# A change to a kernel

A Trainium2 kernel in raw Bass. Each change is traced through the code before it is run; then its result is given, and at the end why.

## The inputs

From the reference program:

~~~python
D_MODEL = 1024
BATCH = 1
SEQ = 1024
DEPTH = 2
GRID_W = 64
Q_BLOCK = 128
HEAD_DIM = 64
N_HEADS_A = 8
N_KV_A = 2
N_HEADS_B = 4
MLA_Q_RANK = 192
MLA_KV_RANK = 128
MLA_NOPE = 64
MLA_ROPE = 32
MLA_V = 64
N_HEADS_C = 4
DIFF_QK = 32
DIFF_V = 64
D_FF = 2816
CONV_W = 3
ROPE_BASE = 10000.0
EPS = 1e-6
A_WIDTH = N_HEADS_A * HEAD_DIM + 2 * N_KV_A * HEAD_DIM
B_WIDTH = MLA_Q_RANK + MLA_KV_RANK + MLA_ROPE
C_WIDTH = 2 * N_HEADS_C * 2 * DIFF_QK + N_HEADS_C * DIFF_V
IN_WIDTH = A_WIDTH + B_WIDTH + C_WIDTH
MIX_WIDTH = N_HEADS_A * HEAD_DIM + N_HEADS_B * MLA_V + N_HEADS_C * DIFF_V
kernel_name = 'hybrid_parallel_heads_encoder'
_drawn_inputs = setup_inputs
def setup_inputs(seed: int = 0) -> dict:
    key = jax.random.key(seed)
    ks = jax.random.split(key, 21)
    def nrm(k, shape, scale):
        return scale * jax.random.normal(k, shape, jnp.float32)
    def gain(k, shape):
        return 1.0 + 0.02 * jax.random.normal(k, shape, jnp.float32)
    L = DEPTH
    return dict(
        x=jax.random.normal(ks[0], (BATCH, SEQ, D_MODEL), jnp.float32),
        norm_attn=gain(ks[1], (L, D_MODEL)),
        w_in=nrm(ks[2], (L, D_MODEL, IN_WIDTH), D_MODEL ** -0.5),
        q_norm_a=gain(ks[3], (L, HEAD_DIM)),
        k_norm_a=gain(ks[4], (L, HEAD_DIM)),
        q_a_norm_b=gain(ks[5], (L, MLA_Q_RANK)),
        w_uq_b=nrm(ks[6], (L, MLA_Q_RANK, N_HEADS_B * (MLA_NOPE + MLA_ROPE)), MLA_Q_RANK ** -0.5),
        kv_a_norm_b=gain(ks[7], (L, MLA_KV_RANK)),
        w_ukv_b=nrm(ks[8], (L, MLA_KV_RANK, N_HEADS_B * (MLA_NOPE + MLA_V)), MLA_KV_RANK ** -0.5),
        lambda_q1_c=nrm(ks[9], (L, DIFF_QK), 0.1),
        lambda_k1_c=nrm(ks[10], (L, DIFF_QK), 0.1),
        lambda_q2_c=nrm(ks[11], (L, DIFF_QK), 0.1),
        lambda_k2_c=nrm(ks[12], (L, DIFF_QK), 0.1),
        subln_c=gain(ks[13], (L, DIFF_V)),
        w_out=nrm(ks[14], (L, MIX_WIDTH, D_MODEL), MIX_WIDTH ** -0.5),
        norm_ffn=gain(ks[15], (L, D_MODEL)),
        w_up=nrm(ks[16], (L, D_MODEL, 2 * D_FF), D_MODEL ** -0.5),
        conv_w=nrm(ks[17], (L, CONV_W, 2 * D_FF), CONV_W ** -0.5),
        conv_b=nrm(ks[18], (L, 2 * D_FF), 0.01),
        w_down=nrm(ks[19], (L, D_FF, D_MODEL), D_FF ** -0.5),
        final_norm=gain(ks[20], (D_MODEL,)),
    )
def setup_inputs(seed=0):
    import zlib
    import numpy as np
    out = dict(_drawn_inputs(seed))
    spreads = {}
    factors = {'norm_attn': 2.745,
     'q_norm_a': 8.0,
     'k_norm_a': 8.0,
     'q_a_norm_b': 8.0,
     'kv_a_norm_b': 8.0,
     'lambda_q1_c': 4.842,
     'lambda_k1_c': 8.0,
     'subln_c': 5.061,
     'norm_ffn': 2.681,
     'conv_b': 5.476,
     'final_norm': 2.952}
    for name, (base, spread) in spreads.items():
        noise = np.random.default_rng([zlib.crc32(name.encode()), seed]).standard_normal(out[name].shape)
        drawn = base * np.exp(spread * noise) if base else spread * noise
        out[name] = __import__('jax').numpy.asarray(drawn.astype(out[name].dtype))
    for name, factor in factors.items():
        out[name] = (out[name] * factor).astype(out[name].dtype)
    return out
~~~

## The kernel

This version passes the check below. Parts that the changes do not touch are left out, as marked.

~~~python
from contextlib import ExitStack
import numpy as np
import concourse.bass as bass
from concourse import mybir
F32 = mybir.dt.float32
F32R = mybir.dt.float32r
F16 = mybir.dt.float16
ALU = mybir.AluOpType
ACT = mybir.ActivationFunctionType
AX = mybir.AxisListType
P = 128
L, T, D = 2, 1024, 1024
KT = D // P
TT = T // P
HALF = 512
# ... lines 16 to 20 left out
FT = FF // P
# ... lines 22 to 55 left out
V_CONV = V_LAM + 4 * CQK
V_LI = V_CONV + 4 * 2 * FT
VW = V_LI + 2
C_ID, C_ONE, C_BLK, C_SC, C_EPS = 0, P, 2 * P, 3 * P, 3 * P + 4
# ... lines 60 to 88 left out
def build(nc, x_in, first_gain, w_in, w_uq, w_ukv, w_out, w_up, w_down, vecs, consts, dist, rope_a, rope_b, out):
# ... lines 90 to 95 left out
    v_d, vc_d = dram("v_d", (2, T, (NKV + NB) * HD)), dram("vc_d", (T, NC * HD))
    x_d = dram("x_d", (KT, P, T))
    ctx = ExitStack()
    with ctx:
        def sb(stack, name, shape, dt=F32):
            return stack.enter_context(nc.sbuf_tensor(name, shape, dt))
# ... lines 102 to 107 stand in the diff
        ident, ones, blk = cst[:, C_ID:C_ID + P], cst[:, C_ONE:C_ONE + P], cst[:, C_BLK:C_BLK + P]
        eps = cst[:, C_EPS:C_EPS + 1]
        ph13 = ExitStack()
        xT, rstd = sb(ph13, "xT", [P, KT, T]), sb(ph13, "rstd", [P, T])
        ph1 = ExitStack()
        ra, rb_ = sb(ph1, "ra", [P, 2, T]), sb(ph1, "rb_", [P, 2, T])
        z, sq, r = sb(ph1, "z", [P, 2, T]), sb(ph1, "sq", [P, T]), sb(ph1, "r", [P, T])
        e = sb(ph1, "e", [P, 2, T])
        rg = sb(ph1, "rg", [P, 4, T], F32R)
        ch, cl = sb(ph1, "ch", [P, 3, T], F32R), sb(ph1, "cl", [P, 3, T], F32R)
        wqh, wql = sb(ph1, "wqh", [P, 2, 384], F32R), sb(ph1, "wql", [P, 2, 384], F32R)
        wkh, wkl = sb(ph1, "wkh", [P, 512], F32R), sb(ph1, "wkl", [P, 512], F32R)
        ph1.close()
        ph3 = ExitStack()
        w1h, w1l = sb(ph3, "w1h", [P, 2 * KT * P], F32R), sb(ph3, "w1l", [P, 2 * KT * P], F32R)
        draw = sb(ph3, "draw", [P, 2, D])
        dnh, dnl = sb(ph3, "dnh", [P, 2, D], F32R), sb(ph3, "dnl", [P, 2, D], F32R)
        ah, al = sb(ph3, "ah", [P, QUAD, T], F32R), sb(ph3, "al", [P, QUAD, T], F32R)
        u, cv = sb(ph3, "u", [P, 2, T + 2]), sb(ph3, "cv", [P, 2, T])
        sq3 = sb(ph3, "sq3", [P, T])
# ... lines 128 to 130 left out
        xr = sb(ring_stack, "xr", [P, 2 * (SLOTS - 2), T], F32R)
        ring_stack.close()
        ckv, swap = xT[:, KT - 1, :], xT[:, KT - 2, :]
        ph2 = ExitStack()
        stack = [[sb(ph2, f"stack{p}{s}", [P, T], F32R) for s in range(4)] for p in range(2)]
        nrm, osum = sb(ph2, "nrm", [P, HALF]), sb(ph2, "osum", [P, HALF])
        pth, ptl = sb(ph2, "pth", [P, NPT, HALF], F32R), sb(ph2, "ptl", [P, NPT, HALF], F32R)
        prob1a = sb(ph2, "prob1a", [P, 2, T])
        vst1 = sb(ph2, "vst1", [P, TT, P], F32R)
        dtab = sb(ph2, "dtab", [P, DW + P], F16)
        ptf = sb(ph2, "ptf", [P, NPT, HALF])
        vfull0 = sb(ph2, "vfull0", [P, TT, P])
        prob1b = sb(ph2, "prob1b", [P, 2, T])
        vfull = [vfull0, sb(ph2, "vfull1", [P, TT, P])]
        prob = sb(ph2, "prob", [P, 2, 4, T])
        vst = [sb(ph2, "vst0", [P, TT, P], F32R), vst1]
        nmx = sb(ph2, "nmx", [P, 2, 8])
        dinv = sb(ph2, "dinv", [P, 4])
        croot, cinv = sb(ph2, "croot", [P, 4 * TT]), sb(ph2, "cinv", [P, 4 * TT])
        rsum, rinv = sb(ph2, "rsum", [P, 2, 8]), sb(ph2, "rinv", [P, 2, 8])
        ph2.close()
        ps = ctx.enter_context(nc.psum_tensor("ps", [P, 8, HALF], F32))
        def sem(name):
# ... lines 154 to 162 stand in the diff
        sq_ready, sq_free, job_ready, job_free = sem("sq_ready"), sem("sq_free"), sem("job_ready"), sem("job_free")
        r_free, latent_ready, out_ready = sem("r_free"), sem("latent_ready"), sem("out_ready")
        roped, split_hi, split_lo, ring_stored = sem("roped"), sem("split_hi"), sem("split_lo"), [sem(f"ring_stored{i}") for i in range(SLOTS)]
        x_stored, rope_loaded = sem("x_stored"), sem("rope_loaded")
        stack_full, v_full = [sem("stack_full0"), sem("stack_full1")], [sem("v_full0"), sem("v_full1")]
        dtab_loaded = sem("dtab_loaded")
        scores_done, max_done, exp_done, mixed = sem("scores_done"), sem("max_done"), sem("exp_done"), sem("mixed")
        trans_done, pt_hi, pt_lo, av_done = sem("trans_done"), sem("pt_hi"), sem("pt_lo"), sem("av_done")
        ratio_done, map_scaled, mixed_first, dinv_done, norm_done, norm_copied, part_copied, o_read, o_ready, mix_hi, mix_lo = (
            sem(n) for n in ("ratio_done", "map_scaled", "mixed_first", "dinv_done", "norm_done", "norm_copied", "part_copied", "o_read", "o_ready", "mix_hi", "mix_lo"))
        lam_exp = sem("lam_exp")
        up_full, up_hi, up_lo, dn_full, dn_hi, dn_lo = (sem(n) for n in ("up_full", "up_hi", "up_lo", "dn_full", "dn_hi", "dn_lo"))
        out_full = [sem("out_full0"), sem("out_full1")]
        x_back = [sem(f"x_back{t}") for t in range(KT)]
        c_summed, c_squared, c_stat, c_root, c_inverted, c_repeated, c_spread, c_normed, c_hi, c_lo = (
            sem(n) for n in ("c_summed", "c_squared", "c_stat", "c_root", "c_inverted", "c_repeated", "c_spread", "c_normed", "c_hi", "c_lo"))
        op_done, stat_done, root_done, rstd_done = sem("op_done"), sem("stat_done"), sem("root_done"), sem("rstd_done")
        up_done, u_ready, tap_mid, conv_done, silu_done, prod_done, a_hi, a_lo = (
            sem(n) for n in ("up_done", "u_ready", "tap_mid", "conv_done", "silu_done", "prod_done", "a_hi", "a_lo"))
        down_done, y_done = sem("down_done"), sem("y_done")
        fin_ready, fin_trans, fin_copied, out_stored = sem("fin_ready"), sem("fin_trans"), sem("fin_copied"), [sem(f"out_stored{i}") for i in range(4)]
        def settle(eng):
            eng.sem_inc(settled[eng.engine.name], 1)
# ... lines 186 to 223 left out
        READY = [x for x in JOB_LIST if x[0] not in ("scq", "sckv", "sa")]
        NR = len(READY)
        def ready_no(kind, a):
            return READY.index((kind, a))
        def item_no(t):
            return ITEMS.index(t)
        stage = [z[:, 0, :], z[:, 1, :], e[:, 0, :], e[:, 1, :], ra[:, 0, :], ra[:, 1, :], rb_[:, 0, :], rb_[:, 1, :]]
        def out_slot(t):
# ... lines 232 to 237 stand in the diff
        LOADED0, VALUES0 = {}, {}
        for hh in range(0, NB + NC + NA, 2):
            g = HEADS[hh][0]
            LOADED0.setdefault(g, LOADED[0])
            VALUES0.setdefault(g, VALUES[0])
# ... lines 243 to 300 left out
        def mix_at(t_, x):
            p0, c0 = HD * x["par"], x["half"] * HALF
            return t_[p0:p0 + HD, bass.ds(x["tile"], 1), c0:c0 + HALF].rearrange("p a n -> p (a n)")
        block = ctx.enter_context(nc.Block())
        @block.sync
        def _(sp):
# ... lines 307 to 313 stand in the diff
                    sp.wait_ge(w_lo, l * NI + n - 1)
                    settle(sp)
                it, w, full = ITEMS[n], wslot(wraw, n % 2), wraw_full[n % 2]
                if it == "uq":
                    sp.dma_start(w[:, 0:384], w_uq[bass.ds(row, 1), 0:P, :].rearrange("a p n -> p (a n)")).then_inc(full, 16)
                    sp.dma_start(w[0:QR - P, 384:768], w_uq[bass.ds(row, 1), P:QR, :].rearrange("a p n -> p (a n)")).then_inc(full, 16)
                elif it == "ukv":
# ... lines 321 to 323 left out
            for n in range(4):
                raw_load(0, n, wait=n >= 2)
            meet(sp, 0, 0)
            for l in range(L):
                sp.dma_start(vec[:, :], vecs[bass.ds(l, 1), :, :].rearrange("a p n -> p (a n)")).then_inc(vec_loaded, 16)
# ... lines 329 to 331 left out
                sp.dma_start(x_d.rearrange("k p t -> p k t"), xT[:, :, :]).then_inc(x_stored, 16)
                def store_event(kind, a):
                    n = event_no(kind, a)
                    stored = ring_stored[SLOT_OF[n]]
                    if (kind, a) in WHOLE:
                        sp.wait_ge(job_free, l * len(FREED) + free_no(kind, a))
                        i = [t for t in range(NT) if TILES[t][0] == "vc"].index(a)
                        sp.dma_start(vc_d.rearrange("(m p) c -> p m c", p=P)[:, :, i * P:(i + 1) * P],
                                     ring(kind, a, 0).bitcast(F32).rearrange("p (m c) -> p m c", m=TT)).then_inc(stored, 16)
                        return
                    for s, ready in enumerate((split_hi, split_lo)):
                        sp.wait_ge(ready, l * len(SPLITS) + split_no(kind, a))
                        src = ring(kind, a, s).bitcast(F32)
                        if kind in ("tr", "tv"):
                            c0 = 0 if kind == "tv" else (1 + a) * P
                            sp.dma_start(v_d[s].rearrange("(m p) c -> p m c", p=P)[:, :, c0:c0 + P],
                                         src.rearrange("p (m c) -> p m c", m=TT)).then_inc(stored, 16)
                        elif kind == "uq":
                            dst = qr_d[s] if a == 0 else qn_d[s, (a - 1) * P:a * P, :]
                            sp.dma_start(dst, src).then_inc(stored, 16)
                        elif kind == "ukv":
                            sp.dma_start(kn_d[s, a * P:(a + 1) * P, :], src).then_inc(stored, 16)
                        elif kind == "kr":
                            sp.dma_start(kr_d[s], src[KR0:KR1, :]).then_inc(stored, 16)
                        else:
# ... lines 357 to 359 left out
                            sp.dma_start(dst[s, i * P:(i + 1) * P, :], src).then_inc(stored, 16)
# ... lines 361 to 448 left out
                for t in range(KT):
                    sp.dma_start(xT[:, t, :], x_d[t]).then_inc(x_back[t], 16)
# ... lines 451 to 464 left out
                for n in range(4):
                    raw_load(l + 1, n, wait=n >= 2, row=(l + 1) % L)
                meet(sp, l, 1)
                settle(sp)
            for t in range(KT):
                sp.wait_ge(fin_copied, t + 1)
                sp.dma_start(out.rearrange("(m p) d -> p m d", p=P)[:, :, t * P:(t + 1) * P],
                             out_slot(t).rearrange("p (m d) -> p m d", m=TT)).then_inc(out_stored[t % 4], 16)
# ... lines 473 to 475 left out
        def _(pool):
            def add_squares(n0, s0, sq_bufs):
                for t in range(1, KT):
                    pool.wait_ge(x_squared, n0 + t + 1)
                    if t > 1:
                        pool.wait_ge(sq_added, s0 + t - 1)
                    pool.tensor_tensor(rstd[:, :], rstd[:, :], sq_bufs[t % len(sq_bufs)], ALU.add).then_inc(sq_added, 1)
            def lo_item(l, n):
                it, w = ITEMS[n], wslot(wraw, n % 2)
                pool.wait_ge(w_hi, l * NI + n + 1)
                if it == "uq":
                    pool.tensor_tensor(wql[:, 0, :], w[:, 0:384], wqh[:, 0, :].bitcast(F32), ALU.subtract)
                    pool.tensor_tensor(wql[0:64, 1, :], w[0:64, 384:768], wqh[0:64, 1, :].bitcast(F32), ALU.subtract).then_inc(w_lo, 1)
                elif it == "ukv":
                    pool.tensor_tensor(wkl[:, :], w[:, 0:512], wkh[:, :].bitcast(F32), ALU.subtract).then_inc(w_lo, 1)
                else:
# ... lines 492 to 498 stand in the diff
                    lo_item(l, n)
                def scale_output(x):
                    rows = slice(HD * x["par"], HD * x["par"] + HD)
                    if x["group"] == "C":
                        return
                    pool.wait_ge(o_read, l * NAB + x["ab"] + 1 + O_CREDIT)
                    pool.wait_ge(norm_copied, l * NU + x["u"] + 1 + N_CREDIT)
                    pool.tensor_tensor(osum[rows, :], osum[rows, :], nrm[rows, :], ALU.mult).then_inc(o_ready, 1)
                    pool.wait_ge(o_ready, l * NU + x["u"] + 1 + O_CREDIT)
                def lo_mix(x):
                    rows = slice(HD * x["par"], HD * x["par"] + HD)
                    pool.wait_ge(mix_hi, l * NU + x["u"] + 1)
                    pool.tensor_tensor(mix_at(xgl, x), osum[rows, :], mix_at(xgh, x).bitcast(F32), ALU.subtract).then_inc(mix_lo, 1)
                    pool.wait_ge(mix_lo, l * NU + x["u"] + 1 + MIX_CREDIT)
                def mix_maps(x, q):
# ... lines 514 to 516 left out
                    pool.tensor_scalar(second_map(q), second_map(q), rinv[:, b, 2 * q + 1:2 * q + 2], None, ALU.mult).then_inc(map_scaled, 1)
# ... lines 518 to 520 left out
                def sum_c():
                    for c in range(2):
                        pool.tensor_tensor(prob1a[:, c, :], xgh[:, 6 + c, :].bitcast(F32), xgl[:, 6 + c, :].bitcast(F32), ALU.add).then_inc(c_summed, 1)
# ... lines 524 to 536 left out
                def lo_out(t):
                    pool.wait_ge(up_hi, l * (KT + FT) + t + 1)
                    pool.tensor_tensor(wslot(w0l, t % 2), wslot(wraw, t % 2), wslot(w0h, t % 2).bitcast(F32), ALU.subtract).then_inc(up_lo, 1)
# ... lines 540 to 547 left out
                def lo_up(f, par):
                    pool.wait_ge(up_hi, l * (KT + FT) + KT + f + 1)
                    pool.tensor_tensor(up_weights(par)[1][:, :], wraw[:, :], up_weights(par)[0][:, :].bitcast(F32), ALU.subtract).then_inc(up_lo, 1)
                def lo_down(g):
                    pool.wait_ge(dn_hi, l * GROUPS + g + 1)
                    pool.tensor_tensor(dnl[:, :, :], draw[:, :, :], dnh[:, :, :].bitcast(F32), ALU.subtract).then_inc(dn_lo, 1)
                def add_square(t):
                    pool.wait_ge(x_squared, l * 16 + 8 + t + 1)
                    if t > 1:
                        pool.wait_ge(sq_added, l * 14 + 7 + t - 1)
                    pool.tensor_tensor(rstd[:, :], rstd[:, :], sq3[:, :], ALU.add).then_inc(sq_added, 1)
# ... lines 559 to 569 left out
                add_squares(l * 16 + 16, l * 14 + 14, [cv[:, 0, :], cv[:, 1, :]])
                meet(pool, l, 1)
        @block.scalar
        def _(act):
            def gained(t, gain, final):
                act.wait_ge(*final)
                act.activation(xgh[:, t, :], xT[:, t, :], ACT.Identity, scale=gain[:, t:t + 1]).then_inc(xg_hi, 1)
            def square(t, final, s0, *bufs):
                act.wait_ge(*final)
                if t > len(bufs):
                    act.wait_ge(sq_added, s0 + t - len(bufs))
                act.activation(rstd[:, :] if t == 0 else bufs[t % len(bufs)], xT[:, t, :], ACT.Square).then_inc(x_squared, 1)
            def hi_item(l, n, wait=True):
                it, w = ITEMS[n], wslot(wraw, n % 2)
                act.wait_ge(wraw_full[n % 2], (l * RAWS[n % 2] + raw_dmas(n)) * 16)
                if it == "uq":
                    act.activation(wqh[:, 0, :], w[:, 0:384], ACT.Copy)
                    act.activation(wqh[0:64, 1, :], w[0:64, 384:768], ACT.Copy).then_inc(w_hi, 1)
                elif it == "ukv":
                    act.activation(wkh[:, :], w[:, 0:512], ACT.Copy).then_inc(w_hi, 1)
                else:
# ... lines 591 to 602 stand in the diff
                    act.activation(two(dst), ps[:, 4 + 2 * (j % 2):6 + 2 * (j % 2), :], ACT.Sqrt, bias=bias, scale=scale).then_inc(job_free, 1)
                def ring_free(kind, a):
                    n = event_no(kind, a)
                    before = [m for m in range(n) if SLOT_OF[m] == SLOT_OF[n]]
                    if before:
                        act.wait_ge(ring_stored[SLOT_OF[n]], (l * RINGS[SLOT_OF[n]] + ring_dmas(before[-1])) * 16)
                    elif SLOT_OF[n] >= 2:
                        act.wait_ge(x_stored, l * 16 + 16)
                def hi_event(kind, a):
                    rows = slice(0, P)
                    if kind == "uq":
                        act.wait_ge(roped, l + 1)
                        src = e[:, 0, :]
                    elif kind == "kr":
                        act.wait_ge(out_ready, l * len(OUTS) + out_no(a))
                        src, rows = e[:, 1, :], slice(KR0, KR1)
                    else:
                        src = z[:, a % 2, :]
# ... lines 621 to 625 left out
                    act.activation(ring(kind, a, 0)[rows, :], src[rows, :], ACT.Copy).then_inc(split_hi, 1)
                def job(kind, a):
                    j = job_no(kind, a)
                    if kind in ("scq", "sckv", "sa"):
                        act.wait_ge(sq_free, l * len(SQUARED) + {"scq": 2, "sckv": 3}.get(kind) if kind != "sa" else l * len(SQUARED) + SQUARED.index(a) + 1)
# ... lines 631 to 637 stand in the diff
                            act.wait_ge(latent_ready, l * 2 + 1)
                        elif kind == "sa" and a == A_TILES[0]:
                            act.wait_ge(latent_ready, l * 2 + 2)
                        elif kind == "sa":
                            act.wait_ge(out_ready, l * len(OUTS) + out_no(a) - 1)
                        if kind == "sa" and TILES[a][0] == "aq":
                            root(j, r[:, :], 1.0, cst[:, C_EPS + 1:C_EPS + 2])
                            return
                        root(j, r[:, :], {"sx": 1.0 / D, "scq": 1.0 / QR, "sckv": 1.0 / KVR, "sa": 1.0 / HD}[kind])
                    elif kind == "uq" and a == 0:
                        act.activation(two(e[:, 0, :]), src, ACT.Copy, scale=SCALE_B).then_inc(job_free, 1)
                    elif kind == "uq":
                        ring_free(kind, a)
                        act.activation(two(ring(kind, a, 0)), src, ACT.Copy, scale=SCALE_B).then_inc(split_hi, 1)
                    elif kind == "ukv" and a < 2:
                        ring_free(kind, a)
                        act.activation(two(ring(kind, a, 0)), src, ACT.Copy).then_inc(split_hi, 1)
                    elif kind == "ukv":
                        act.wait_ge(split_lo, l * len(SPLITS) + (split_no("uq", 0) if a == 3 else split_no("kr", 1)))
                        act.activation(two(e[:, 3 - a, :]), src, ACT.Copy).then_inc(job_free, 1)
                    else:
                        ring_free(kind, a)
                        s4 = src.rearrange("p b (m c) -> p (b m) c", m=4)
                        dst = ring(kind, a, 0).rearrange("p (m c) -> p m c", m=TT)
                        if (kind, a) in WHOLE:
                            act.activation(dst.bitcast(F32), s4, ACT.Copy).then_inc(job_free, 1)
                        else:
                            act.activation(dst, s4, ACT.Copy).then_inc(split_hi, 1)
                def exp_item(x, i):
                    it, b = x["item0"] + i, x["half"]
                    act.wait_ge(max_done, l * NS + it + 1)
                    if x["group"] == "C":
# ... lines 670 to 678 left out
                        scale = -1.0
                    else:
                        dst, scale = prob[:, b, i, :], 1.0
                    act.activation(two(dst), score_banks(i), ACT.Exp, bias=nmx[:, b, i:i + 1],
                                   scale=scale, accum_out=rsum[:, b, i:i + 1]).then_inc(exp_done, 1)
                nxt = 2
                for t in range(NT):
# ... lines 686 to 704 left out
                    if t in SQUARED:
# ... lines 706 to 709 left out
                        act.activation(sq[0:rows, :], (ckv if t == 2 else z[:, t % 2, :])[0:rows, :], ACT.Square).then_inc(sq_ready, 1)
                    if t - 1 in A_TILES:
                        hi_event("z", t - 1)
                def copy_norm(x):
                    act.wait_ge(norm_done, l * NU + x["u"] + 1)
                    act.wait_ge(o_ready, l * NU + x["u"] + O_CREDIT)
                    act.activation(nrm[:, :], ps[:, 7 - x["half"], :], ACT.Copy).then_inc(norm_copied, 1)
                def copy_part(x):
# ... lines 718 to 722 left out
                    act.activation(osum[there, :], ps[here, 6 + x["half"], :], ACT.Copy).then_inc(part_copied, 1)
                def hi_mix(x):
                    act.wait_ge(o_ready, l * NU + x["u"] + 1 + O_CREDIT)
                    rows = slice(HD * x["par"], HD * x["par"] + HD)
                    act.activation(mix_at(xgh, x), osum[rows, :], ACT.Copy).then_inc(mix_hi, 1)
                def act_unit(x, prev, nx, after):
                    for s in range(8):
# ... lines 730 to 737 left out
                        act.activation((ptf if x["group"] == "C" else pth)[:, s % NPT, :], ps[:, 4 + s % 2, :], ACT.Copy).then_inc(pt_hi, 1)
# ... lines 739 to 746 left out
                        if x["k"] == NU - 1 and s < 2:
                            act.wait_ge(c_summed, l * 2 + s + 1)
                            act.activation(prob1b[:, s, :], prob1a[:, s, :], ACT.Square).then_inc(c_squared, 1)
                        if x["k"] == NU - 1 and s == 5:
                            act.wait_ge(c_stat, l * 2 + 2)
                            act.activation(croot[:, :], ps[:, 2, 0:4 * TT], ACT.Sqrt, bias=eps, scale=1.0 / HD).then_inc(c_root, 1)
                        if x["k"] == NU - 1 and s >= 6:
                            c = s - 6
                            act.wait_ge(c_inverted, l + 1)
                            act.activation(crep[c].rearrange("p (m n) -> p m n", n=HD), cinv[:, 2 * TT * c:2 * TT * (c + 1)].unsqueeze(2).to_broadcast([P, 2 * TT, HD]),
                                           ACT.Copy).then_inc(c_repeated, 1)
                def hi_out(t):
# ... lines 759 to 763 left out
                    act.activation(wslot(w0h, t % 2), wslot(wraw, t % 2), ACT.Copy).then_inc(up_hi, 1)
# ... lines 765 to 769 left out
                for c in range(2):
                    act.wait_ge(c_normed, l * 2 + c + 1)
                    act.activation(xgh[:, 6 + c, :], prob1b[:, c, :], ACT.Copy).then_inc(c_hi, 1)
                hi_mix(last)
                def hi_up(f, par):
# ... lines 775 to 779 left out
                    act.activation(up_weights(par)[0][:, :], wraw[:, :], ACT.Copy).then_inc(up_hi, 1)
                def hi_down(g):
# ... lines 782 to 786 left out
                    act.activation(down_weights(g)[0], draw[:, :, :], ACT.Copy).then_inc(dn_hi, 1)
# ... lines 788 to 792 left out
                act.wait_ge(vec_loaded, l * 16 + 16)
# ... lines 794 to 799 left out
                act.activation(two(sq3[:, :]), ps[:, 4:6, :], ACT.Sqrt, bias=eps, scale=1.0 / D).then_inc(root_done, 1)
                hi_down(0)
                def mid_tap(f, c):
# ... lines 803 to 805 left out
                    act.activation(cv[:, c, :], u[:, c, 1:T + 1], ACT.Identity,
                                   scale=vec[:, bass.ds(f + (V_CONV + 2 * FT + c * FT), 1)],
                                   bias=vec[:, bass.ds(f + (V_CONV + 6 * FT + c * FT), 1)]).then_inc(tap_mid, 1)
# ... lines 809 to 811 left out
                def hi_a(m, q):
# ... lines 813 to 815 left out
                    act.activation(ah[:, q, :], cv[:, 0, :], ACT.Copy).then_inc(a_hi, 1)
# ... lines 817 to 830 left out
                for n in range(2):
                    hi_item(l + 1, n, wait=False)
                for t in range(KT):
                    final = (y_done, (l + 1) * (16 * GROUPS) - 16 + 2 * t + 2)
                    gained(t, vec[:, V_NEXT:V_NEXT + KT], final)
                    square(t, final, l * 14 + 14, cv[:, 0, :], cv[:, 1, :])
                meet(act, l, 1)
            act.wait_ge(stat_done, L + 1)
            act.activation(r[:, 0:TT], ps[:, 4, 0:TT], ACT.Sqrt, bias=eps, scale=1.0 / D).then_inc(root_done, 1)
            for t in range(KT):
                if t >= 2:
                    act.wait_ge(fin_trans, t - 1)
                act.activation(z[:, t % 2, :], xT[:, t, :], ACT.Identity, scale=vec[:, V_NEXT + t:V_NEXT + t + 1]).then_inc(fin_ready, 1)
        @block.vector
        def _(dve):
            step = Steps(dve, dve_step)
            for s, n in ((pt_lo, PT_CREDIT), (exp_done, EXP_CREDIT), (av_done, AV_CREDIT), (o_read, O_CREDIT), (o_ready, O_CREDIT), (norm_copied, N_CREDIT), (mix_lo, MIX_CREDIT)):
                for c in range(n):
                    dve.memset(small[64:65, 6:7], 0.0).then_inc(s, 1)
                    dve.wait_ge(s, c + 1)
            def lo_gained(t, n, gain):
                dve.wait_ge(xg_hi, n)
# ... lines 853 to 864 stand in the diff
                    dve.wait_ge(proj_done, l * NT + t + 1)
                    zz = ckv if t == 2 else z[:, t % 2, :]
                    if t == 2:
                        dve.wait_ge(x_stored, l * 16 + 16)
                    if ("z", t - 2) in SPLITS:
                        dve.wait_ge(split_lo, l * len(SPLITS) + split_no("z", t - 2))
                    if t == 14:
                        dve.wait_ge(job_ready, l * NR + ready_no("tv", 12) + 1)
                    if t == 1:
                        dve.tensor_tensor(two(z[0:CQ1, 1, :]), ps[0:CQ1, 2:4, :], two(rstd[0:CQ1, :]), ALU.mult)
                        dve.tensor_tensor(two(e[KR0:KR1, 1, :]), ps[KR0:KR1, 2:4, :], two(rstd[KR0:KR1, :]), ALU.mult).then_inc(z_ready, 1)
                        dve.wait_ge(z_ready, l * NT + t + 1)
                        return
                    for b in range(2):
                        src, dst, rs = ps[:, 2 * (t % 2) + b, :], zz[:, b * HALF:(b + 1) * HALF], rstd[:, b * HALF:(b + 1) * HALF]
                        if TILES[t][0] == "cq_":
                            i = C_TILES.index(t) // 2
                            ins = dve.scalar_tensor_tensor(dst, src, cst[:, C_SC + i:C_SC + i + 1], rs, ALU.mult, ALU.mult)
                        else:
                            ins = dve.tensor_tensor(dst, src, rs, ALU.mult)
                    ins.then_inc(z_ready, 1)
                    dve.wait_ge(z_ready, l * NT + t + 1)
                def rope(v, tab, r0, r1, shift, other):
# ... lines 888 to 890 left out
                    step(dve.tensor_tensor(other[r0:r1, :], other[r0:r1, :], tab[r0:r1, 1, :], ALU.mult))
                    step(dve.tensor_tensor(v[r0:r1, :], v[r0:r1, :], tab[r0:r1, 0, :], ALU.mult))
# ... lines 893 to 898 left out
                def wait_root(kind, a=0):
                    dve.wait_ge(job_free, l * len(FREED) + free_no(kind, a))
                def lo_event(kind, a):
                    dve.wait_ge(split_hi, l * len(SPLITS) + split_no(kind, a))
                    hi, lo = ring(kind, a, 0), ring(kind, a, 1)
                    src = None
                    if (kind, a) in JOB_LIST:
                        j = job_no(kind, a)
                        src = ps[:, 4 + 2 * (j % 2):6 + 2 * (j % 2), :]
                    if kind == "uq" and a:
                        ins = dve.scalar_tensor_tensor(two(lo), src, SCALE_B, two(hi.bitcast(F32)), ALU.mult, ALU.subtract)
                    elif kind == "ukv":
                        ins = dve.tensor_tensor(two(lo), src, two(hi.bitcast(F32)), ALU.subtract)
                    elif kind in ("tr", "tv"):
                        ins = dve.tensor_tensor(lo.rearrange("p (m c) -> p m c", m=TT), src.rearrange("p b (m c) -> p (b m) c", m=4),
                                                hi.bitcast(F32).rearrange("p (m c) -> p m c", m=TT), ALU.subtract)
                    else:
                        rows = slice(KR0, KR1) if kind == "kr" else slice(0, P)
                        src = {"uq": e[:, 0, :], "kr": e[:, 1, :]}.get(kind, z[:, a % 2, :])
                        ins = dve.tensor_tensor(lo[rows, :], src[rows, :], hi[rows, :].bitcast(F32), ALU.subtract)
                    ins.then_inc(split_lo, 1)
                def per_head(t):
                    wait_root("sa", t)
                    zz = z[:, t % 2, :]
                    g = V_QG if TILES[t][0] == "aq" else V_KG
                    step(dve.reciprocal(r[:, :], r[:, :]))
                    step(dve.scalar_tensor_tensor(zz, zz, vec[:, g:g + 1], r[:, :], ALU.mult, ALU.mult))
                    rope(zz, ra, 0, P, 16, r).then_inc(out_ready, 1)
                    dve.wait_ge(out_ready, l * len(OUTS) + out_no(t))
                def max_item(x, i):
                    b = x["half"]
                    dve.wait_ge(scores_done, l * NS + x["item0"] + i + 1)
                    src = score_banks(i)
                    if x["group"] == "C":
                        if x["u"] == U_C and i == 0:
                            dve.wait_ge(dtab_loaded, l * 16 + 16)
                        off = T - P - P * (4 * b + i // 2)
                        settle(dve)
                        dve.tensor_tensor_reduce(src, src, two(dtab[:, off:off + T]), SLOPES[x["h"]], 3.0e38, ALU.add, ALU.min,
                                                 nmx[:, b, i:i + 1]).then_inc(max_done, 1)
# ... lines 939 to 945 stand in the diff
                dve.wait_ge(vec_loaded, l * 16 + 16)
                for i in range(2):
                    a, b = V_LAM + 2 * i * CQK, V_LAM + (2 * i + 1) * CQK
                    step(dve.tensor_tensor(vec[:, a:a + CQK], vec[:, a:a + CQK], vec[:, b:b + CQK], ALU.mult))
                    step(dve.tensor_reduce(small[:, i:i + 1], vec[:, a:a + CQK], AX.X, ALU.add))
                step(dve.tensor_tensor(small[:, 5:6], vec[:, V_SUB:V_SUB + 1], vec[:, V_LI + 1:V_LI + 2], ALU.mult))
                evacuate(2)
                wait_root("scq")
                step(dve.reciprocal(r[:, :], r[:, :]))
# ... lines 955 to 958 left out
                wait_root("sckv")
                step(dve.reciprocal(r[:, :], r[:, :]))
# ... lines 961 to 969 left out
                dve.wait_ge(job_free, l * len(FREED) + free_no("uq", 0))
# ... lines 971 to 987 left out
                def mix_maps(x, i):
# ... lines 989 to 997 left out
                    dve.scalar_tensor_tensor(prob[:, b, i, :], second_map(i), rinv[:, b, c], prob[:, b, i, :],
                                             ALU.mult, ALU.add).then_inc(mixed, 1)
                def reciprocal_sums(x):
# ... lines 1001 to 1005 left out
                    dve.reciprocal(dinv[:, 0:4], sums).then_inc(dinv_done, 1)
                def sum_output(x):
                    rows, there = slice(HD * x["par"], HD * x["par"] + HD), part_rows(x)[1]
                    if x["group"] == "C":
# ... lines 1010 to 1012 left out
                        dve.tensor_tensor(osum[rows, :], ps[rows, 6 + x["half"], :], nrm[rows, :], ALU.mult).then_inc(o_ready, 1)
# ... lines 1014 to 1016 left out
                def dve_unit(x, prev, nx, after):
                    for s in range(8):
# ... lines 1019 to 1027 left out
                        if x["group"] != "C":
                            dve.wait_ge(pt_hi, l * (8 * NU) + x["u"] * 8 + s + 1)
                            dve.tensor_tensor(ptl[:, s % NPT, :], ps[:, 4 + s % 2, :], pth[:, s % NPT, :].bitcast(F32), ALU.subtract).then_inc(pt_lo, 1)
# ... lines 1031 to 1034 left out
                        if x["k"] == NU - 1 and s == 5:
                            dve.wait_ge(c_root, l + 1)
                            dve.reciprocal(cinv[:, :], croot[:, :]).then_inc(c_inverted, 1)
                def scale_c(c):
                    dve.wait_ge(c_spread, l * 2 + c + 1)
                    dve.scalar_tensor_tensor(two(prob1b[:, c, :]), two(prob1a[:, c, :]), small[:, 5:6], ps[:, 2 * c:2 * c + 2, :],
                                             ALU.mult, ALU.mult).then_inc(c_normed, 1)
                def lo_c(c):
                    dve.wait_ge(c_hi, l * 2 + c + 1)
                    dve.tensor_tensor(xgl[:, 6 + c, :], prob1b[:, c, :], xgh[:, 6 + c, :].bitcast(F32), ALU.subtract).then_inc(c_lo, 1)
# ... lines 1045 to 1054 left out
                for t in range(KT):
                    dve.wait_ge(op_done, l * KT + t + 1)
                    dve.wait_ge(x_back[t], l * 16 + 16)
                    dve.tensor_tensor(two(xT[:, t, :]), ps[:, 2 * (t % 2):2 * (t % 2) + 2, :], two(xT[:, t, :]), ALU.add).then_inc(x_final, 1)
# ... lines 1059 to 1061 left out
                dve.reciprocal(rstd[:, :], sq3[:, :]).then_inc(rstd_done, 1)
# ... lines 1063 to 1081 left out
                def gate_value(f):
                    dve.wait_ge(silu_done, l * FT + f + 1)
                    dve.tensor_tensor(cv[:, 0, :], cv[:, 0, :], cv[:, 1, :], ALU.mult).then_inc(prod_done, 1)
                def lo_a(f, q):
                    dve.wait_ge(a_hi, l * FT + f + 1)
                    dve.tensor_tensor(al[:, q, :], cv[:, 0, :], ah[:, q, :].bitcast(F32), ALU.subtract).then_inc(a_lo, 1)
                def lo_up(f, par):
                    dve.wait_ge(up_hi, l * (KT + FT) + KT + f + 1)
                    dve.tensor_tensor(up_weights(par)[1][:, :], wraw[:, :], up_weights(par)[0][:, :].bitcast(F32), ALU.subtract).then_inc(up_lo, 1)
                def lo_down(g):
                    dve.wait_ge(dn_hi, l * GROUPS + g + 1)
                    hi, lo = down_weights(g)
                    dve.tensor_tensor(lo, draw[:, :, :], hi.bitcast(F32), ALU.subtract).then_inc(dn_lo, 1)
# ... lines 1095 to 1135 left out
                for j in range(16):
                    add_down(GROUPS - 1, j)
                    if j % 2:
                        dve.wait_ge(y_done, l * (16 * GROUPS) + 16 * (GROUPS - 1) + j + 1)
                        if j > 2:
                            lo_gained(j // 2 - 1, l * 16 + 16 + j // 2, vec[:, V_NEXT:V_NEXT + KT])
                lo_gained(KT - 1, l * 16 + 24, vec[:, V_NEXT:V_NEXT + KT])
                meet(dve, l, 1)
            dve.wait_ge(root_done, L + 1)
            dve.reciprocal(r[:, TT:2 * TT], r[:, 0:TT]).then_inc(rstd_done, 1)
            dve.wait_ge(rstd_done, L + 1)
            for t in range(KT):
                dve.wait_ge(fin_trans, t + 1)
                if t >= 4:
                    dve.wait_ge(out_stored[t % 4], 16 * (t // 4))
                dve.tensor_tensor(out_slot(t).rearrange("p (m d) -> p m d", m=TT),
                                  ps[:, 2 * (t % 2):2 * (t % 2) + 2, :].rearrange("p b (m d) -> p (b m) d", m=4),
                                  r[:, TT:2 * TT].unsqueeze(2).to_broadcast([P, TT, P]), ALU.mult).then_inc(fin_copied, 1)
# ... lines 1154 to 1166 stand in the diff
                for n, (a, x_) in enumerate(((wh_, xh), (wl_, xh), (wh_, xl))):
                    for b in range(2):
                        ins = pe.matmul(outs[b], a, x_[:, b * HALF:(b + 1) * HALF], start=start and n == 0, stop=stop and n == 2)
                return ins
            for l in range(L):
                def project(t):
# ... lines 1173 to 1180 stand in the diff
                            pe.wait_ge(xg_lo, l * 16 + k + 1)
                        ins = three(outs, wslot(w0h, t % 2)[:, k * P:(k + 1) * P], wslot(w0l, t % 2)[:, k * P:(k + 1) * P],
                                    xgh[:, k, :], xgl[:, k, :], k == 0, k == KT - 1)
                    ins.then_inc(proj_done, 1)
                def bank(j, b):
                    return ps[:, 4 + 2 * (j % 2) + b, :]
                def squares_sum(j, n, lhsT, src, start, stop):
                    pe.wait_ge(sq_ready, l * len(SQUARED) + n + 1)
                    for b in range(2):
                        ins = pe.matmul(bank(j, b), lhsT, src[:, b * HALF:(b + 1) * HALF], start=start, stop=stop)
                    return ins
                def job(kind, a):
                    j = job_no(kind, a)
                    if j >= 2:
                        if JOB_LIST[j - 2] in FREED:
# ... lines 1196 to 1202 stand in the diff
                    elif kind == "scq":
                        squares_sum(j, 1, ones[0:64, :], sq[0:64, :], False, True).then_inc(sq_free, 1)
                        ins = None
                    elif kind in ("sckv", "sa"):
                        n = 2 if kind == "sckv" else SQUARED.index(a)
                        squares_sum(j, n, ones if kind == "sckv" else blk, sq[:, :], True, True).then_inc(sq_free, 1)
                        ins = None
                    elif kind == "uq":
# ... lines 1211 to 1216 left out
                    elif kind == "ukv":
# ... lines 1218 to 1222 left out
                    else:
                        if kind == "tr":
                            pe.wait_ge(job_free, l * len(FREED) + free_no("ukv", 2 + a))
                            src = e[:, 1 - a, :]
                        else:
                            pe.wait_ge(z_ready, l * NT + a + 1)
                            src = z[:, a % 2, :]
# ... lines 1230 to 1254 left out
                for t in range(NT):
# ... lines 1256 to 1260 left out
                    if t == 1:
                        squares_sum(job_no("scq", 0), 0, ones, sq[:, :], True, False).then_inc(sq_free, 1)
# ... lines 1263 to 1332 left out
                pe.wait_ge(job_free, (l + 1) * len(FREED))
# ... lines 1334 to 1339 left out
                def out_tile(t):
# ... lines 1341 to 1344 left out
                    else:
                        pe.wait_ge(x_final, l * KT + KT + t - 1)
# ... lines 1347 to 1358 left out
                def up(f, par):
# ... lines 1360 to 1362 left out
                    if first and f == 0:
                        pe.wait_ge(x_final, l * KT + KT + KT)
                        for k in range(KT):
                            pe.wait_ge(xg_lo, l * 16 + 8 + k + 1)
# ... lines 1367 to 1401 left out
                def pe_step(m, q):
                    f = m * QUAD + q
                    up(f, q % 2)
                    if isinstance(f, int) and f == 0:
                        pe.wait_ge(sq_added, l * 14 + 14)
# ... lines 1407 to 1495 left out
~~~

## The check

Each version is built for the chip and then run in the instruction-level simulator with its race detector on. The run must end, and the outputs must be finite and agree with the reference within bounds. A version can fail by a data race, a semaphore race, a deadlock, NaN or inf, wrong values, a read of memory that it has not written, or a refusal by the build. The simulator fills memory that was never written with NaN and refuses most reads of bytes that still belong to an earlier tile.

## Change 1, to the kernel above

~~~diff
--- before.py
+++ after.py
@@ -102,6 +102,7 @@
         vec, cst = sb(ctx, "vec", [P, VW]), sb(ctx, "cst", [P, CW])
         gain0 = sb(ctx, "gain0", [P, KT])
         small = sb(ctx, "small", [P, 10])
+        xsum, xroot, xinv = (sb(ctx, n, [P, TT]) for n in ("xsum", "xroot", "xinv"))
         xgh, xgl = sb(ctx, "xgh", [P, KT, T], F32R), sb(ctx, "xgl", [P, KT, T], F32R)
         wraw = sb(ctx, "wraw", [P, 2 * KT * P])
         w0h, w0l = sb(ctx, "w0h", [P, 2 * KT * P], F32R), sb(ctx, "w0l", [P, 2 * KT * P], F32R)
@@ -154,9 +155,10 @@
             return ctx.enter_context(nc.semaphore(name))
         fence = sem("fence")
         settled = {n: sem("settled_" + n) for n in ("PE", "DVE", "Activation", "Pool", "SP")}
-        x_loaded, const_loaded, vec_loaded = sem("x_loaded"), sem("const_loaded"), sem("vec_loaded")
+        const_loaded, vec_loaded = sem("const_loaded"), sem("vec_loaded")
         dve_step = sem("dve_step")
-        xt_done = sem("xt_done")
+        xt_done, xt_copied, x_root, x_inverted = sem("xt_done"), sem("xt_copied"), sem("x_root"), sem("x_inverted")
+        x_in_full = [sem(f"x_in_full{m}") for m in range(TT)]
         x_final, x_squared, sq_added, xg_hi, xg_lo = (sem(n) for n in ("x_final", "x_squared", "sq_added", "xg_hi", "xg_lo"))
         wraw_full = [sem("wraw_full0"), sem("wraw_full1")]
         w_hi, w_lo, proj_done, z_ready = sem("w_hi"), sem("w_lo"), sem("proj_done"), sem("z_ready")
@@ -232,6 +234,8 @@
             return (e, ra)[t // 2 % 2][:, t % 2, :]
         def score_banks(i):
             return ps[:, 2 * ((i + 1) % 2):2 * ((i + 1) % 2) + 2, :]
+        def first_banks(t):
+            return ps[:, 2 * (t % 4):2 * (t % 4) + 2, :]
         def two(ap):
             return ap.rearrange("p (b n) -> p b n", b=2)
         LOADED, VALUES = [0, 0], [0, 0]
@@ -307,7 +311,7 @@
             sp.dma_start(cst[:, :], consts).then_inc(const_loaded, 16)
             sp.dma_start(gain0[:, :], first_gain).then_inc(const_loaded, 16)
             for m in range(TT):
-                sp.dma_start(stage[m], x_in[m * P:(m + 1) * P, :]).then_inc(x_loaded, 16)
+                sp.dma_start(stage[m], x_in[m * P:(m + 1) * P, :]).then_inc(x_in_full[m], 16)
             def raw_load(l, n, wait=True, row=None):
                 row = l if row is None else row
                 if wait:
@@ -492,7 +496,7 @@
                     pool.tensor_tensor(wslot(w0l, it % 2), w, wslot(w0h, it % 2).bitcast(F32), ALU.subtract).then_inc(w_lo, 1)
             for n in range(2):
                 lo_item(0, n)
-            add_squares(0, 0, [sq[:, :]])
+            pool.sem_inc(sq_added, KT - 1)
             meet(pool, 0, 0)
             for l in range(L):
                 for n in range(2, NI):
@@ -591,12 +595,22 @@
                     if wait:
                         act.wait_ge(proj_done, l * NT + it - 1)
                     act.activation(wslot(w0h, it % 2), w, ACT.Copy).then_inc(w_hi, 1)
-            for n in range(2):
-                hi_item(0, n, wait=False)
             act.wait_ge(const_loaded, 32)
             for t in range(KT):
-                gained(t, gain0, (x_final, t + 1))
-                square(t, (x_final, t + 1), 0, sq[:, :])
+                if t < KT // 2:
+                    act.wait_ge(x_final, t + 1)
+                else:
+                    act.wait_ge(xt_done, t + 1)
+                act.activation(two(xgh[:, t, :]), first_banks(t), ACT.Identity, scale=gain0[:, t:t + 1]).then_inc(xg_hi, 1)
+                if t >= KT // 2:
+                    act.activation(two(xT[:, t, :]), first_banks(t), ACT.Copy).then_inc(xt_copied, 1)
+                if t < 2:
+                    hi_item(0, t, wait=False)
+            for m in range(TT):
+                act.wait_ge(x_in_full[m], 16)
+                act.activation(stage[m], stage[m], ACT.Square, accum_out=xsum[:, m:m + 1]).then_inc(x_squared, 1)
+            act.wait_ge(x_squared, TT)
+            act.activation(xroot[:, :], xsum[:, :], ACT.Sqrt, bias=eps, scale=1.0 / D).then_inc(x_root, 1)
             meet(act, 0, 0)
             for l in range(L):
                 def root(j, dst, scale, bias=eps):
@@ -631,7 +645,9 @@
                     else:
                         act.wait_ge(job_ready, l * NR + ready_no(kind, a) + 1)
                     src = ps[:, 4 + 2 * (j % 2):6 + 2 * (j % 2), :]
-                    if kind in ("sx", "scq", "sckv", "sa"):
+                    if kind == "sx" and l == 0:
+                        act.activation(two(rstd[:, :]), src, ACT.Copy).then_inc(job_free, 1)
+                    elif kind in ("sx", "scq", "sckv", "sa"):
                         if kind == "scq":
                             act.wait_ge(r_free, l + 1)
                         elif kind == "sckv":
@@ -853,12 +869,24 @@
                 dve.scalar_tensor_tensor(xgl[:, t, :], xT[:, t, :], gain[:, t:t + 1], xgh[:, t, :].bitcast(F32),
                                          ALU.mult, ALU.subtract).then_inc(xg_lo, 1)
             dve.wait_ge(const_loaded, 32)
+            def first_copy(t):
+                dve.wait_ge(xt_done, t + 1)
+                dve.tensor_copy(two(xT[:, t, :]), first_banks(t)).then_inc(x_final, 1)
+            def first_lo(t):
+                if t < KT // 2:
+                    dve.wait_ge(xg_hi, t + 1)
+                else:
+                    dve.wait_ge(xt_copied, t - 3)
+                dve.scalar_tensor_tensor(two(xgl[:, t, :]), first_banks(t), gain0[:, t:t + 1], two(xgh[:, t, :].bitcast(F32)),
+                                         ALU.mult, ALU.subtract).then_inc(xg_lo, 1)
+            first_copy(0)
             for t in range(KT):
-                dve.wait_ge(xt_done, t + 1)
-                dve.tensor_copy(two(xT[:, t, :]), ps[:, 2 * (t % 2):2 * (t % 2) + 2, :]).then_inc(x_final, 1)
-                if t:
-                    lo_gained(t - 1, t, gain0)
-            lo_gained(KT - 1, KT, gain0)
+                if t + 1 < KT // 2:
+                    first_copy(t + 1)
+                first_lo(t)
+            dve.wait_ge(x_root, 1)
+            dve.reciprocal(xinv[:, :], xroot[:, :]).then_inc(x_inverted, 1)
+            dve.sem_inc(x_final, KT // 2)
             meet(dve, 0, 0)
             for l in range(L):
                 def evacuate(t):
@@ -939,7 +967,10 @@
                     else:
                         dve.tensor_reduce(nmx[:, b, i:i + 1], src, AX.XY, ALU.max, negate=True).then_inc(max_done, 1)
                 wait_root("sx")
-                dve.reciprocal(rstd[:, :], r[:, :]).then_inc(r_free, 1)
+                if l == 0:
+                    dve.sem_inc(r_free, 1)
+                else:
+                    dve.reciprocal(rstd[:, :], r[:, :]).then_inc(r_free, 1)
                 dve.wait_ge(r_free, l + 1)
                 evacuate(0)
                 evacuate(1)
@@ -1154,13 +1185,19 @@
         @block.tensor
         def _(pe):
             pe.wait_ge(const_loaded, 32)
-            for t in range(KT):
-                if t == 0:
-                    pe.wait_ge(x_loaded, 16 * TT)
-                if t >= 2:
-                    pe.wait_ge(x_final, t - 1)
+            def first_transpose(t, m):
+                return pe.transpose(ps[:, 2 * (t % 4) + m // 4, m % 4 * P:(m % 4 + 1) * P], stage[m][:, t * P:(t + 1) * P], ident)
+            for m in range(TT):
+                pe.wait_ge(x_in_full[m], 16)
+                for t in range(KT // 2):
+                    ins = first_transpose(t, m)
+                    if m == TT - 1:
+                        ins.then_inc(xt_done, 1)
+            for t in range(KT // 2, KT):
+                pe.wait_ge(x_final, t - 3)
+                pe.wait_ge(xg_lo, t - 3)
                 for m in range(TT):
-                    ins = pe.transpose(ps[:, 2 * (t % 2) + m // 4, (m % 4) * P:(m % 4 + 1) * P], stage[m][:, t * P:(t + 1) * P], ident)
+                    ins = first_transpose(t, m)
                 ins.then_inc(xt_done, 1)
             pe.drain().then_inc(fence, 1)
             def three(outs, wh_, wl_, xh, xl, start, stop):
@@ -1173,8 +1210,13 @@
                     pe.wait_ge(w_lo, l * NI + item_no(t) + 1)
                     if t >= 2:
                         pe.wait_ge(z_ready, l * NT + t - 1)
-                    if t == 0:
+                    if t == 0 and l == 0:
+                        pe.wait_ge(xg_lo, 5)
+                        pe.wait_ge(xt_copied, 1)
+                    elif t == 0:
                         pe.wait_ge(x_final, l * KT + KT)
+                    elif t == 1 and l == 0:
+                        pe.wait_ge(xt_copied, KT // 2)
                     outs = [ps[:, 2 * (t % 2) + b, :] for b in range(2)]
                     for k in range(KT):
                         if t == 0:
@@ -1196,7 +1238,12 @@
                             pe.wait_ge(job_free, l * len(FREED) + free_no(*JOB_LIST[j - 2]))
                         else:
                             pe.wait_ge(split_lo, l * len(SPLITS) + split_no(*JOB_LIST[j - 2]))
-                    if kind == "sx":
+                    if kind == "sx" and l == 0:
+                        pe.wait_ge(xt_copied, KT // 2)
+                        pe.wait_ge(x_inverted, 1)
+                        for m in range(TT):
+                            ins = pe.transpose(ps[:, 4 + m // 4, m % 4 * P:(m % 4 + 1) * P], xinv[:, m:m + 1].to_broadcast([P, P]), ident)
+                    elif kind == "sx":
                         pe.wait_ge(sq_added, l * 14 + 7)
                         for b in range(2):
                             ins = pe.matmul(bank(j, b), ones, rstd[:, b * HALF:(b + 1) * HALF], start=True, stop=True)
~~~

### Trace

1. Hunks in order.
   - `xsum, xroot, xinv` are added, each [P, 8].
   - `x_loaded` gives way to eight `x_in_full[m]`; `xt_copied`, `x_root` and `x_inverted` are new.
   - `first_banks(t)` is banks 2*(t%4) and the next.
   - The x loads increment one semaphore each.
   - Pool's `add_squares(0, 0, ...)` becomes `pool.sem_inc(sq_added, KT - 1)`.
   - ACT makes `xgh` from PSUM, copies `xT` for t=4..7, squares `stage[m]` in place and takes the roots.
   - ACT's `sx` job at l=0 copies PSUM to `rstd`.
   - DVE copies `xT` for t=0..3, makes `xgl` from PSUM, inverts the roots and adds 4 to `x_final`.
   - DVE replaces the l=0 reciprocal by `sem_inc(r_free, 1)`.
   - PE transposes four column tiles m-outer, then four t-outer.
   - PE's `project` gets new waits for t=0 and t=1.
   - PE's `sx` at l=0 becomes eight transposes of `xinv`.

2. First half on PE. For m=0, `x_in_full[0]` reaches 16 by its own DMA alone, so the partial-count hazard of a shared DMA semaphore is absent. Then t=0..3 write columns 0..127 of banks 0, 2, 4, 6. At m=4 the writes go to banks 1, 3, 5, 7. At m=7 each t increments `xt_done`, giving 1..4. The Trainium skill (TensorE) states that matmuls start and complete in program order, so `xt_done` = t+1 covers all eight blocks of t. While DVE reads banks 0,1 at `xt_done` 1, PE is at m=7, t=1..3, in banks 3, 5, 7: different banks.

3. Can DVE and ACT meet in one bank? For t=0, DVE copies banks 0,1 and makes `x_final` 1; ACT waits `x_final` 1, reads them and makes `xg_hi` 1; `first_lo(0)` waits `xg_hi` 1. In between DVE copies t=1 from banks 2,3, which ACT may read only at `x_final` 2. For t=3, no further copy is issued; `first_lo(3)` waits `xg_hi` 4. The three accesses to each bank are chained.

4. Second half. PE at t=4 waits `x_final` 1 and `xg_lo` 1 before rewriting banks 0,1. `xg_lo` 1 follows `xg_hi` 1, so all three readers are finished. At t=7 it waits 4 and 4. ACT at t=4 waits `xt_done` 5, writes `xgh`, then `xT`, with `xt_copied` 1. `first_lo(4)` waits `xt_copied` 1, and at t=7 it waits 4. It reads `xgh[:, 4, :]`, written by the ACT instruction before the copy that increments. ACT is a strict FIFO by the skill's queue account, and the later, equally long instruction's completion carries the semaphore; the order holds.

5. Is there a cycle? ACT t=4 needs PE t=4, which needs `xg_lo` 1, which needs ACT t=0. `hi_item(0, 0)` and `hi_item(0, 1)` need only the weight loads that SP issues without waiting (`wait=n >= 2`). Pool's `lo_item` needs `w_hi`; SP's n=2 and n=3 need `w_lo`. Nothing ahead of the meets needs SP's n=2 and n=3, so no cycle closes.

6. In-place Square. `act.activation(stage[m], stage[m], ACT.Square, accum_out=xsum[:, m:m + 1])` waits only for the load, while PE also reads `stage[m]`. Could it overwrite x too early? The preceding ACT loop waited `xt_done` 8 at t=7, which is the last transpose of all. The overwrite is safe. Input and output are the same elementwise pattern. `xsum` has eight columns, each written before `xroot` reads it, since ACT waits `x_squared` 8.

7. Later writers of the stage buffers. DVE reaches its meet only after `x_root` 1, and ACT after issuing the Sqrt behind the completed squares. Rope loads and z/e writes follow the meets. The body of `meet` and the rope-load lines are left out; the printed order puts SP's layer work behind `meet(sp, 0, 0)`. The `x_d` store of `xT` also stands behind it. ACT's `xT` copies are earlier on its queue than squares awaited by semaphore, and DVE's copies were awaited through `x_final`.

8. Counters. `x_final`: 4 + 4 = 8, as before. The bare `sem_inc` does not wait for the datapath, but it stands behind `x_root`, by which time ACT and PE have passed every preamble wait on `x_final`. The added 4 cannot satisfy an early wait falsely. `sq_added`: 7 at once; the next waits are 8 (`l * 14 + 7 + t - 1` at t=2) and higher. `x_squared`: 8; next wait 9. `xg_hi` and `xg_lo`: 8 each. At l=1, `sq_added` 21 = 7 + 14.

9. `project(0)` at l=0 writes banks 0,1, last holding t=4. Their readers are ACT (`xt_copied` 1) and `first_lo(4)` (`xg_lo` 5), both awaited. Dropping `x_final` 8 loses nothing, because `xgh`/`xgl` are guarded per k by `xg_lo` k+1: k=0 waits 1, k=7 waits 8. `project(1)` writes banks 2,3; `xt_copied` 4 covers ACT, and the k=7 wait of `project(0)` covers `first_lo(5)`.

10. `sx` at l=0 writes banks 4 and 5, while ACT reads `4 + 2 * (j % 2)`. These agree when `sx` has an even job number; `JOB_LIST` is left out, though old `j >= 2` handling and `scq` at t=1 fit `sx` being job 0. Banks 4,5 last held t=6. `xt_copied` 4 clears ACT; `x_inverted` 1 comes from a DVE instruction issued after `first_lo(7)`. That reciprocal also waited for `x_root`, a chain long after `first_lo`'s start, but is completion of `first_lo(6)` certain? DVE is strict FIFO; besides, `first_lo(7)` lies between, and `project(0)`, if it precedes, waits `xg_lo` 8.

11. Values of `sx`. The operand is `xinv[p, m]` repeated over 128 columns; out = in.T @ identity, so out[i, j] = `xinv[j, m]` on every partition i. Column m%4*128+j of bank 4+m//4 is token m*128+j, which is the order `two(rstd)` takes. `xroot` is sqrt(sum/1024 + eps) and its reciprocal is the wanted rstd. Output is fp32 into PSUM, 128 columns inside one bank. The input is a zero-step free dimension with dim 0 stepping one row, which is the partition form the skill's SBUF page requires. `ins` is the last transpose for the shared tail, which is left out.

12. `r` and `rstd`. ACT's Copy into `rstd` increments `job_free`; DVE's `wait_root("sx")` precedes `sem_inc(r_free, 1)` and `evacuate(0)`. No l=0 instruction reads `r` before scq writes it, so early release is harmless. At l=1 the wait is `r_free` 2, met by the reciprocal.

13. Operand rules. `first_lo` has one PSUM tensor input, `first_banks(t)`, the other being SBUF; shapes are [P, 2, 512] throughout. No Pool instruction touches PSUM. Space grows by three 32-byte rows per partition before padding; the total cannot be formed from the printed lines. Ten semaphores net are added; the printed names stay well below 256.

14. Weighing. No fault was found. The riskiest new access is the in-place Square of `stage[m]`, closed by `act.wait_ge(xt_done, t + 1)` at t=7; second is the `sx` write to banks 4,5, closed by `pe.wait_ge(x_inverted, 1)`. What remains is the unseen `JOB_LIST` order, `meet`, and the builder's treatment of a broadcast transpose operand. The forecast is a pass.

Verdict before the run: it passes the check (chance of passing: 83 in 100).

### Result

The version passed the check. It also gave the right result on a Trainium2 chip.

## Why change 1 passed

A near version failed with a data race:

~~~text
PsumBankConflict: PSUM bank conflict (core 0): Activation READ(ps) and the earlier DVE READ(ps) both use PSUM bank 0, partitions 0-31, and nothing orders them: the earlier instruction is DVE instruction #15 and engine Activation is only synchronized with DVE instructions through #0.
Prior Instruction I-5454 : DVE TensorCopy wait:S[xt_done]>=1 out=[dt.float32@xT_set:[[8192, 128], [1, 1024]]] in=[dt.float32@ps_set:[[4096, 128], [1, 1024]]]  update:S[x_final]++1
[cut]
~~~

From that version to this one:

~~~diff
--- before.py
+++ after.py
@@ -598,5 +598,8 @@
             act.wait_ge(const_loaded, 32)
             for t in range(KT):
-                act.wait_ge(xt_done, t + 1)
+                if t < KT // 2:
+                    act.wait_ge(x_final, t + 1)
+                else:
+                    act.wait_ge(xt_done, t + 1)
                 act.activation(two(xgh[:, t, :]), first_banks(t), ACT.Identity, scale=gain0[:, t:t + 1]).then_inc(xg_hi, 1)
                 if t >= KT // 2:
@@ -606,5 +609,5 @@
             for m in range(TT):
                 act.wait_ge(x_in_full[m], 16)
-                act.activation(sq[:, :], stage[m], ACT.Square, accum_out=xsum[:, m:m + 1]).then_inc(x_squared, 1)
+                act.activation(stage[m], stage[m], ACT.Square, accum_out=xsum[:, m:m + 1]).then_inc(x_squared, 1)
             act.wait_ge(x_squared, TT)
             act.activation(xroot[:, :], xsum[:, :], ACT.Sqrt, bias=eps, scale=1.0 / D).then_inc(x_root, 1)
@@ -867,14 +870,21 @@
                                          ALU.mult, ALU.subtract).then_inc(xg_lo, 1)
             dve.wait_ge(const_loaded, 32)
-            for t in range(KT):
+            def first_copy(t):
+                dve.wait_ge(xt_done, t + 1)
+                dve.tensor_copy(two(xT[:, t, :]), first_banks(t)).then_inc(x_final, 1)
+            def first_lo(t):
                 if t < KT // 2:
-                    dve.wait_ge(xt_done, t + 1)
-                    dve.tensor_copy(two(xT[:, t, :]), first_banks(t)).then_inc(x_final, 1)
-                dve.wait_ge(xg_hi, t + 1)
+                    dve.wait_ge(xg_hi, t + 1)
+                else:
+                    dve.wait_ge(xt_copied, t - 3)
                 dve.scalar_tensor_tensor(two(xgl[:, t, :]), first_banks(t), gain0[:, t:t + 1], two(xgh[:, t, :].bitcast(F32)),
                                          ALU.mult, ALU.subtract).then_inc(xg_lo, 1)
+            first_copy(0)
+            for t in range(KT):
+                if t + 1 < KT // 2:
+                    first_copy(t + 1)
+                first_lo(t)
             dve.wait_ge(x_root, 1)
             dve.reciprocal(xinv[:, :], xroot[:, :]).then_inc(x_inverted, 1)
-            dve.wait_ge(xt_copied, KT // 2)
             dve.sem_inc(x_final, KT // 2)
             meet(dve, 0, 0)
~~~

The easiest place to break was PSUM read sharing: DVE and ACT both read `first_banks(t)`. The Trainium skill's PSUM page counts a ScalarE read against a VectorE read on one bank and quadrant as a collision, so semaphores must order even two reads.

In the near version both `dve.tensor_copy(two(xT[:, t, :]), first_banks(t))` and ACT's Identity waited only `xt_done` t+1. The message names ACT's read against the DVE TensorCopy with `wait:S[xt_done]>=1` on bank 0, which is t=0. Here ACT waits `x_final` t+1 for t=0..3. That semaphore is the copy's own increment, so the order is copy, Identity (`xg_hi`), `first_lo`.

For t=4..7 ACT reads the banks twice. The near version's `dve.wait_ge(xg_hi, t + 1)` released DVE after the first read only; a second conflict there is likely, but the message does not name it. Now `dve.wait_ge(xt_copied, t - 3)` waits for ACT's copy.

PE rewrites the banks only after `x_final` t-3 and `xg_lo` t-3. This version passed on the chip; no chip run of the near one is shown, but the skill page measures such read pairs as an error.

The trace in hindsight. The deciding step is 3, which chains copy, Identity and `first_lo` on each bank, with step 4 for the second half.

One false number, step 8: "`x_squared`: 8; next wait 9". `add_square` waits `l * 16 + 8 + t + 1`. `sq_added` grows 14 a layer, 7 of them from `add_squares`, so `add_square` runs seven times, from t=1 by the same pattern, and the first wait is 10. Its calls are left out; nothing depends on it.

Step 7 rests on the left-out `meet` and rope loads, step 10 on the left-out `JOB_LIST`. The pass settles for the checker the doubts on job parity, `meet` and the broadcast transpose operand; the chip's right result agrees with that.

To carry over. When a change lets two engines evacuate the same PSUM bank, check that a semaphore orders even their reads, and that, where one engine reads the bank twice in a row, the last of these reads, not the first, releases the other.
